# A change to a kernel

A Trainium2 kernel in raw Bass for eight cores. Each change is traced through the code before it is run; then its result is given, and at the end why.

## The inputs

From the reference program:

~~~python
D_MODEL = 1024
BATCH = 16
SEQ = 4096
DEPTH = 1
DEC_BATCH = 8
DEC_SEQ = 16
PAST_LEN = 4096
N_ATT_HEADS = 8
HEAD_DIM = 64
ATT_DIM = N_ATT_HEADS * HEAD_DIM
N_CONV_GROUPS = 8
CONV_DIM = N_CONV_GROUPS * HEAD_DIM
CONV_WIDTH = 3
D_FF = 4 * D_MODEL
Q_BLOCK = 128
NORM_EPS = 1e-6
PROJ_DIM = 3 * ATT_DIM + N_ATT_HEADS + 3 * CONV_DIM
ATT_SCALE = HEAD_DIM ** -0.5
def setup_inputs(seed: int = 0) -> dict:
    key = jax.random.key(seed)
    ks = jax.random.split(key, 24)
    def nrm(k, shape, scale=1.0):
        return jax.random.normal(k, shape, jnp.float32) * scale
    return {
        'x_prompt': nrm(ks[0], (BATCH, SEQ, D_MODEL)),
        'x_sample': nrm(ks[1], (DEC_BATCH, DEC_SEQ, D_MODEL)),
        'cache_k': nrm(ks[2], (DEPTH, DEC_BATCH, PAST_LEN, N_ATT_HEADS, HEAD_DIM)),
        'cache_v': nrm(ks[3], (DEPTH, DEC_BATCH, PAST_LEN, N_ATT_HEADS, HEAD_DIM)),
        'cache_logf': jax.nn.log_sigmoid(3.0 + nrm(ks[4], (DEPTH, DEC_BATCH, PAST_LEN, N_ATT_HEADS))),
        'cache_conv': nrm(ks[5], (DEPTH, DEC_BATCH, CONV_WIDTH - 1, CONV_DIM), 0.5),
        'c_prompt': nrm(ks[6], (BATCH, D_MODEL)),
        'c_sample': nrm(ks[7], (DEC_BATCH, D_MODEL)),
        'w_ada': nrm(ks[8], (DEPTH, D_MODEL, 6 * D_MODEL), 0.2 * D_MODEL ** -0.5),
        'b_ada': nrm(ks[9], (DEPTH, 6 * D_MODEL), 0.01),
        'g_norm1': 1.0 + nrm(ks[10], (DEPTH, D_MODEL), 0.05),
        'g_norm2': 1.0 + nrm(ks[11], (DEPTH, D_MODEL), 0.05),
        'w_in': nrm(ks[12], (DEPTH, D_MODEL, PROJ_DIM), D_MODEL ** -0.5),
        'b_f': 3.0 + nrm(ks[13], (DEPTH, N_ATT_HEADS), 0.5),
        'w_conv': nrm(ks[14], (DEPTH, CONV_WIDTH, CONV_DIM), CONV_WIDTH ** -0.5),
        'g_attn_out': 1.0 + nrm(ks[15], (DEPTH, ATT_DIM), 0.05),
        'g_conv_out': 1.0 + nrm(ks[16], (DEPTH, CONV_DIM), 0.05),
        'w_out': nrm(ks[17], (DEPTH, D_MODEL, D_MODEL), D_MODEL ** -0.5),
        'w_up': nrm(ks[18], (DEPTH, D_MODEL, D_FF), D_MODEL ** -0.5),
        'w_down': nrm(ks[19], (DEPTH, D_FF, D_MODEL), D_FF ** -0.5),
        'w_ada_final': nrm(ks[20], (D_MODEL, 2 * D_MODEL), 0.2 * D_MODEL ** -0.5),
        'b_ada_final': nrm(ks[21], (2 * D_MODEL,), 0.01),
        'g_final': 1.0 + nrm(ks[22], (D_MODEL,), 0.05),
    }
~~~

## The kernel

This version passes the check below. Parts that the changes do not touch are left out, as marked.

~~~python
import contextlib
import numpy as np
import concourse.bass as bass
import concourse.mybir as mybir
from concourse.bass_utils import run_bass_kernel_spmd
F32 = mybir.dt.float32
BF16 = mybir.dt.bfloat16
AF = mybir.ActivationFunctionType
ALU = mybir.AluOpType
D = 1024
NH = 8
HD = 64
ATT = 512
CONV = 512
DFF = 4096
PROJ = 3080
EPS = 1e-6
# ... lines 18 to 23 stand in the diff
class Group:
    def __init__(self, idx, si, g, ntok, hist, first, last):
        self.idx, self.si, self.g = idx, si, g
# ... lines 27 to 72 left out
class Plan:
    def __init__(self, groups, PT):
        self.groups = groups
        self.bank, self.ordinal, self.before = {}, {}, {}
# ... lines 77 to 80 left out
        self.blocks, self.block_of = [], {}
        self.order = {}
        NG = len(groups)
        n = ntri = noff = nfac = 0
        for G in groups:
            i = G.idx
            self.step0[i], self.tri0[i], self.off0[i], self.fac0[i] = n, ntri, noff, nfac
            n += len(G.steps)
# ... lines 89 to 94 stand in the diff
        for v in range(8):
            self.use(("mc", v))
        for it in range(-1, NG + 1):
            A = groups[it] if 0 <= it < NG else None
            B = groups[it - 1] if it >= 1 else None
            C = groups[it + 1] if it + 1 < NG else None
            if it >= 0:
                self.order[it] = phase1_order(A, B)
                if B is not None:
                    for b in range(8):
                        self.block(("up", it - 1, b), ("up", it - 1, b * 4 + 3))
                for kind, s in self.order[it]:
                    if kind == "qk":
                        self.use(("SA", it, s), 2 * ((self.step0[it] + s) % 2), False)
# ... lines 109 to 167 left out
    def use(self, key, bank=None, counted=True):
        if bank is None:
            bank = self.ring % 4
            self.ring += 1
        self.bank[key], self.ordinal[key] = bank, self.count[bank]
        self.before[key] = self.latest[bank]
        self.latest[bank] = key
        if counted:
            self.count[bank] += 1
    def block(self, key, last_use):
        self.block_of[key] = len(self.blocks)
        self.blocks.append((key, last_use))
def build_program(cfg):
    S = cfg["S"]
    NSEQ = cfg["NSEQ"]
    PAST = cfg["P"]
    T = cfg["T"]
    PT = PAST // 128
# ... lines 186 to 193 left out
    cvec = din("cvec", [4, D])
# ... lines 195 to 199 left out
    w_ada = din("w_ada", [D, 6 * D])
    b_ada = din("b_ada", [6 * D])
    g1 = din("g1", [D])
    g2 = din("g2", [D])
    w_in = din("w_in", [D, PROJ])
    b_f = din("b_f", [NH])
    w_conv = din("w_conv", [3, CONV])
    g_att = din("g_att", [ATT])
    g_conv = din("g_conv", [CONV])
    w_out = din("w_out", [D, D])
    w_up = din("w_up", [D, DFF])
    w_down = din("w_down", [DFF, D])
    w_adaf = din("w_adaf", [D, 2 * D])
# ... lines 213 to 224 left out
    win_b = dscr("win_b", [D, PROJ], BF16)
    wout_b = dscr("wout_b", [3, D, D], BF16)
    modd = dscr("modd", [4, 8 * D], F32)
    wup_b = dscr("wup_b", [D, DFF], BF16)
    wdn_b = dscr("wdn_b", [DFF, D], BF16)
    groups = []
# ... lines 231 to 235 left out
    for s_ in range(1, NSEQ):
        add_groups(s_)
    NG = len(groups)
    plan = Plan(groups, PT)
    c0_ = 3 * ATT + NH
    in_col = {"q": 0, "k": ATT, "v": 2 * ATT, "b": c0_, "c": c0_ + CONV, "u": c0_ + 2 * CONV}
    def group(it):
        return groups[it] if 0 <= it < NG else None
    def x_rows(G):
        return xs if G.sample else xp[G.si]
    def out_rows(G):
        return (ys, ks, vs, lfs, convs) if G.sample else (yp[G.si], kp[G.si], vp[G.si], lfp[G.si], convp[G.si])
    stack = contextlib.ExitStack()
    def sbuf(name, shape, dt):
        return stack.enter_context(nc.sbuf_tensor(name, list(shape), dt))
    def view(t, off, shape, dt):
        es = 2 if dt == BF16 else 4
        n = int(np.prod(shape[1:]))
        ap = t[:, off // 4:(off + n * es) // 4]
        if dt != F32:
            ap = ap.bitcast(dt)
        if len(shape) == 3:
            ap = ap.rearrange("p (a b) -> p a b", b=shape[2])
# ... lines 259 to 270 stand in the diff
    kfacB = sbuf("kfacB", [128, maxtiles, NH], BF16)
    dfac = sbuf("dfac", [128, 4, NH, 4], F32)
    cfac = sbuf("cfac", [128, 4, 4], F32)
    wring = sbuf("wring", [128, 3, 8, 512], BF16)
    u1 = sbuf("u1", [128, 8200], F32)
    aT = view(u1, 0, [128, 32, GW], BF16)
    modr = u1[0:4, 0:8 * D]
    kst = view(u1, 0, [128, 4, ATT], F32)
    vst = view(u1, 8192, [128, 4, ATT], F32)
    ycv = view(u1, 16384, [128, 4, GW], F32)
# ... lines 281 to 291 stand in the diff
    Pr = view(xpr, 0, [128, 4, 2, GW], BF16)
    hT = sbuf("hT", [128, 8, GW], BF16)
    h0r = sbuf("h0r", [128, 2 * D], F32)
    h0 = view(h0r, 0, [128, 4, D], BF16)
    sqa = view(h0r, 0, [128, 4, GW], BF16)
    sqc = sbuf("sqc", [128, 4, GW], BF16)
    mTr = sbuf("mTr", [128, 2 * D], F32)
    mT = view(mTr, 0, [128, 8, GW], BF16)
    qT = sbuf("qT", [128, 4, GW], BF16)
# ... lines 301 to 308 stand in the diff
    lfst = sbuf("lfst", [128, 4, NH], F32)
    flx = sbuf("flx", [128, 4, NH], F32)
    identF = sbuf("identF", [128, 128], F32)
# ... lines 312 to 317 left out
    gcol = sbuf("gcol", [128, 3, 8], F32)
    wflb = sbuf("wflb", [128, 8, NH], BF16)
    wcv = sbuf("wcv", [128, 4, 3], F32)
    bfb = sbuf("bfb", [128, NH], F32)
    cT = sbuf("cT", [128, 8, 4], F32)
# ... lines 323 to 326 left out
    EPSC, SSP, LNP, RSP, SSF, LNF, RSF, SSN, LNN, RSN, STL, STR = 0, 4, 8, 12, 16, 20, 24, 28, 32, 36, 40, 48
    def sem(name):
# ... lines 329 to 342 stand in the diff
    s_hPD, s_hPA, s_hND, s_hNA = sem("hP_dve"), sem("hP_act"), sem("hN_dve"), sem("hN_act")
    s_flx, s_fle, s_fll, s_lf = sem("flx_sum"), sem("flx_exp"), sem("flx_ln"), sem("lf_made")
    s_lfz, s_ft, s_fc, s_kd, s_ko, s_kf = (sem("lfst_zeroed"), sem("Ftok_made"), sem("F_chain"), sem("kfac_diff"),
                                           sem("kfac_off_diff"), sem("kfac_made"))
    s_dd, s_df, s_cf = sem("dfac_diff"), sem("dfac_made"), sem("cfac_made")
    s_q, s_k, s_kT, s_v, s_Vr = sem("q_made"), sem("kst_made"), sem("kT_made"), sem("vst_made"), sem("Vr_made")
    d_lf, d_k, d_v, d_cv = sem("lf_out"), sem("k_out"), sem("v_out"), sem("conv_out")
    s_P, s_tri, s_fac, s_Vs = sem("P_made"), sem("P_masked"), sem("P_factored"), sem("Vs_made")
    s_back, s_off, s_offs, s_pair = sem("pv_step_done"), sem("off_tiles_done"), sem("acc_rescaled"), sem("pair_done")
    s_ll, s_rec, s_att, s_sqa = sem("L_log"), sem("L_recip"), sem("att_made"), sem("att_squares")
    s_r, s_aT, s_dnr, s_dn, s_x2 = (sem("relu_made"), sem("aT_made"), sem("down_block_read"), sem("down_scaled"),
                                    sem("x2_made"))
    s_sl, s_sr = sem("group_norm_ln"), sem("group_norm_rstd")
    s_sqF, s_lnF, s_rsF, s_ym, s_y = (sem("x2_squares"), sem("x2_ln"), sem("x2_rstd"), sem("y_scaled"), sem("y_made"))
    d_y = [sem("y_out%d" % i) for i in range(4)]
    s_o, s_sqN, s_lnN, s_rsN, s_h0N = sem("x1_sums"), sem("x1_squares"), sem("x1_ln"), sem("x1_rstd"), sem("h0N_made")
    s_u, s_cu0, s_cu, s_ch, s_y1, s_y2, s_y3, s_z, s_sqc = (
        sem("u_made"), sem("cu_head"), sem("cu_made"), sem("chist_made"), sem("conv1"), sem("conv2"), sem("conv3"),
        sem("z_made"), sem("conv_squares"))
    d_ck, d_cvb, d_lfc, d_cconv = [sem("ck_in%d" % i) for i in range(4)], sem("cache_v_in"), sem("clf_in"), sem("cconv_in")
    s_lcj, s_lc, s_ckT = sem("cache_F_step"), sem("cache_F"), sem("ckT_made")
    ntl0 = [int(v) for v in np.cumsum([0] + [G.ntl for G in groups])]
    tiles_before = [[sum(G.ntl > tl for G in groups[:i]) for tl in range(4)] for i in range(NG + 1)]
# ... lines 366 to 371 stand in the diff
            return s_mc, i + 1
        if k == "fl":
# ... lines 374 to 384 left out
        if k == "S" or k == "SA":
# ... lines 386 to 413 left out
    def bank(key):
        return psum[:, plan.bank[key], :]
    def claim(e, key):
        old = plan.before[key]
        if old is not None:
            e.wait_ge(*freed(old))
    def written(e, key):
        e.wait_ge(full[plan.bank[key]], plan.ordinal[key] + 1)
    def filled(ins, key):
# ... lines 423 to 432 stand in the diff
        i = G.idx
        hl, j = G.steps[a - plan.step0[i]]
# ... lines 435 to 437 left out
        elif j == G.j0 - 1:
            e.wait_ge(s_off, plan.off0[i] + hl + 1)
        else:
            e.wait_ge(s_back, plan.step0[i] - 4 * i - plan.off0[i] + hl * (G.nk - 1 - has_off) + j + 1 - (has_off if j >= G.j0 else 0))
    def heads_made(i, cc):
        return 4 * sum(not G.sample for G in groups[:i]) + cc + 1
    def pe_program(e):
# ... lines 445 to 455 left out
        def values(A, s):
# ... lines 457 to 465 left out
            if j >= j0:
                e.wait_ge(s_tri, plan.tri0[i] + hl * A.ntl + j - j0 + 1)
                if j < nk - 1:
                    e.wait_ge(s_fac, plan.fac0[i] + hl * (A.ntl - 1) + j - j0 + 1)
                if j == j0 and j0 > 0:
                    e.wait_ge(s_offs, 2 * (plan.off0[i] + hl) + 2)
# ... lines 472 to 516 left out
        def h_transposes(name, G, b):
# ... lines 518 to 524 left out
            filled(ins, key)
        def projection(name, G, s):
            for p in range(4):
                key = (name, G.idx, p)
                claim(e, key)
                for c in range(8):
                    ins = mm(bank(key)[:, 0:G.W], wring[:, s, c, p * 128:(p + 1) * 128], hT[:, c, 0:G.W], c == 0, c == 7)
                filled(ins, key)
        def projection_tile(name, G, s, tl):
            key = (name, G.idx, tl)
            claim(e, key)
            for c in range(8):
# ... lines 537 to 542 stand in the diff
            key = ("ada", v)
            claim(e, key)
            for c in range(8):
                ins = mm(bank(key)[0:4, :], sT[:, c, :], wring[:, s, c, :], c == 0, c == 7)
            filled(ins, key)
        for v in range(8):
            key = ("mc", v)
            claim(e, key)
            e.wait_ge(s_modr, 2 * v + 2)
            for c in range(8):
                ins = e.transpose(bank(key)[:, c * 4:c * 4 + 4], modr[:, v * D + c * 128:v * D + (c + 1) * 128],
                                  identF[0:4, 0:4])
            filled(ins, key)
        for it in range(-1, NG + 1):
            A, B, C = group(it), group(it - 1), group(it + 1)
            if it >= 0:
                if A is not None:
# ... lines 560 to 562 left out
                    if A.sample:
                        e.wait_ge(s_ckT, PT)
# ... lines 565 to 579 left out
            if A is not None:
# ... lines 581 to 584 left out
                for w, sq in enumerate((sqa, sqc)):
                    for c in range(4):
                        for tl in range(A.ntl):
                            col = 4 * w + tl
# ... lines 589 to 600 left out
            if C is not None:
# ... lines 602 to 619 left out
                if i == 0:
                    e.wait_ge(d_wfl, 16)
# ... lines 622 to 665 left out
    def act_program(e):
        def ssq(src, G, tl, ss, ln, rs, n, s_sq, s_ln, s_rs):
            TW = G.TW
            e.activation(h0[0:TW, tl, :], src, AF.Square, accum_out=small[0:TW, ss + tl:ss + tl + 1]).then_inc(s_sq, 1)
# ... lines 670 to 674 left out
        def modulated(name, G, b, sc, sh, s_h):
            key = (name, G.idx, b)
            written(e, key)
            for cc in range(2):
# ... lines 679 to 686 stand in the diff
            A, B, C = group(it), group(it - 1), group(it + 1)
            for kind, s in plan.order[it] if it >= 0 else ():
                if kind == "tn" and s % 2 == 1:
                    modulated("tn", B, s, 2, 3, s_hNA)
                elif kind == "qk":
                    hl, j = A.steps[s]
                    W = A.W
                    a = plan.step0[it] + s
# ... lines 695 to 698 left out
                    written(e, ("S", it, s))
                    b = plan.bank["SA", it, s]
                    e.activation(Pr[0:TWk, a % 4, :, c0:W], psum[0:TWk, b:b + 2, c0:W], AF.Exp,
                                 scale=ATT_SCALE).then_inc(s_P, 1)
                elif kind == "pv" and A.steps[s][1] == A.nk - 1:
                    hl, W = A.steps[s][0], A.W
                    e.wait_ge(s_pair, 4 * it + hl + 1)
                    if hl > 0:
                        e.wait_ge(s_att, 4 * it + hl)
# ... lines 708 to 713 stand in the diff
                def by_tile(t, c):
                    return t[0:TW, c:c + 8].rearrange("p (a b) -> p a b", b=4)[:, :, 0:A.ntl]
# ... lines 716 to 734 left out
            for p in range(4):
                if C is not None:
                    written(e, ("q", C.idx, p))
                    e.copy(qT[:, p, 0:C.W], bank(("q", C.idx, p))[:, 0:C.W]).then_inc(s_q, 1)
# ... lines 739 to 747 stand in the diff
                    e.copy(cu[:, cc, 2:2 + C.W], bank(("u", i, cc))[:, 0:C.W]).then_inc(s_u, 1)
                for tl in range(ntl):
                    written(e, ("k", i, tl))
# ... lines 751 to 753 left out
                for tl in range(ntl):
                    written(e, ("v", i, tl))
# ... lines 756 to 762 left out
                if C.j0 > 0:
                    e.wait_ge(s_ko, plan.off0[i] // 4 + 1)
# ... lines 765 to 772 left out
    def dve_program(e):
        def down_out(B, half):
            for tl in range(B.ntl):
# ... lines 776 to 779 left out
                e.tensor_tensor(tmp[0:B.TW, m % 2, :], bank(("dn", B.idx, half, tl))[0:B.TW, :],
                                modb[0:B.TW, 2, half * 512:half * 512 + 512], ALU.mult).then_inc(s_dn, 1)
        def modulated(name, G, b, sc, sh, s_h):
            key = (name, G.idx, b)
            written(e, key)
            for cc in range(2):
                c = 2 * b + cc
                e.tensor_scalar(hT[:, c, 0:G.W], bank(key).bitcast(BF16)[:, cc * 512:cc * 512 + G.W],
                                modc[:, G.si, sc, c:c + 1], modc[:, G.si, sh, c:c + 1], ALU.mult, ALU.add).then_inc(s_h, 1)
        def first_norm(C, tiles):
            for tl in tiles:
                n = ntl0[C.idx] + tl
                e.wait_ge(s_rsP, n + 1)
                e.tensor_scalar(h0[0:C.TW, tl, :], xin[0:C.TW, n % 2, :], small[0:C.TW, RSP + tl:RSP + tl + 1], None,
                                ALU.mult).then_inc(s_h0P, 1)
# ... lines 795 to 797 left out
        def attended(A, hl):
            e.wait_ge(s_rec, 4 * A.idx + hl + 1)
            e.tensor_tensor(mT[:, hl, 0:A.W], bank(("O", A.idx, hl))[:, 0:A.W], rec[:, 0:A.W], ALU.mult).then_inc(s_att, 1)
        def rescale(A, hl):
            i, W, ntl = A.idx, A.W, A.ntl
            pw = min(W, 128)
            e.wait_ge(s_off, plan.off0[i] + hl + 1)
            for acc in (("O", i, hl), ("L", i, hl)):
                t = bank(acc)[:, 0:W].rearrange("p (t c) -> p t c", c=pw)
                e.tensor_tensor(t, t, cfac[:, hl, 0:ntl].unsqueeze(2).to_broadcast([128, ntl, pw]), ALU.mult).then_inc(s_offs, 1)
        def decay(A, s):
            hl, j = A.steps[s]
            a, t = plan.step0[A.idx] + s, j - A.j0 + 1
            blk = Pr[:, a % 4, :, t * 128:GW].rearrange("p q (i c) -> p q i c", c=128)
            e.wait_ge(s_P, a + 1)
            e.tensor_tensor(blk, blk, dfac[:, t, 2 * hl:2 * hl + 2, t:4].unsqueeze(3).to_broadcast([128, 2, 4 - t, 128]),
                            ALU.mult).then_inc(s_fac, 1)
        def relu(B, f):
            m = 32 * B.idx + f
            if m >= 4:
# ... lines 818 to 824 stand in the diff
        e.reciprocal(ctmp[:, :, :], ctmp[:, :, :]).then_inc(s_silu, 1)
        e.wait_ge(s_silu, 2)
        e.tensor_tensor(sT[:, :, :], cT[:, :, :], ctmp[:, :, :], ALU.mult).then_inc(s_silu, 1)
        for v in range(16):
            e.wait_ge(d_brow[v % 2], 16 * (v // 2 + 1))
            written(e, ("ada", v))
            e.tensor_tensor(modr[:, v * 512:(v + 1) * 512], bank(("ada", v))[0:4, :], brow[:, v % 2, :],
                            ALU.add).then_inc(s_modr, 1)
            if v == 7 or v == 13:
                first_norm(groups[0], (0, 1) if v == 7 else (2, 3))
        for v in range(8):
            written(e, ("mc", v))
            e.tensor_copy(modcol[:, v, :, :], bank(("mc", v))[:, 0:32].rearrange("p (c s) -> p c s", s=4)).then_inc(s_mc, 1)
        e.wait_ge(s_modr, 16)
        e.scalar_tensor_tensor(modr[:, 7 * D:8 * D], modr[:, 7 * D:8 * D], 1.0, gfrow, ALU.add, ALU.mult).then_inc(s_arow, 1)
        e.wait_ge(s_mc, 8)
        for s_ in range(3):
            for dst, scv, gi in ((0, 1, 0), (2, 4, 1)):
                e.scalar_tensor_tensor(modc[:, s_, dst, :], modcol[:, scv, :, s_], 1.0, gcol[:, gi, :], ALU.add,
                                       ALU.mult).then_inc(s_modc, 1)
            for dst, srcv in ((1, 0), (3, 3)):
                e.tensor_copy(modc[:, s_, dst, :], modcol[:, srcv, :, s_]).then_inc(s_modc, 1)
# ... lines 847 to 858 stand in the diff
                waiting = None
                for kind, s in plan.order[it]:
# ... lines 861 to 866 left out
                    elif kind == "pv":
# ... lines 868 to 872 left out
                            rescale(A, hl)
                        if j == A.nk - 1:
# ... lines 875 to 880 stand in the diff
                if waiting is not None:
                    attended(A, waiting)
            if B is not None:
                if groups[it - 1].first:
                    e.wait_ge(d_modb, 16 * 3 * (1 + sum(G.first for G in groups[:it - 1])))
                down_out(B, 0)
# ... lines 887 to 892 stand in the diff
                i, W, TW, ntl, j0, nk = C.idx, C.W, C.TW, C.ntl, C.j0, C.nk
                n0 = ntl0[i]
                if C.sample:
                    written(e, ("cG",))
                    for j in range(PT):
                        if j > 0:
                            e.wait_ge(s_lcj, j)
                        e.tensor_tensor(Eend[:, j + 1, :], bank(("cG",))[:, j * NH:(j + 1) * NH], Eend[:, j, :],
                                        ALU.add).then_inc(s_lc if j == PT - 1 else s_lcj, 1)
                    e.wait_ge(s_lc, 1)
                    written(e, ("cF",))
# ... lines 904 to 909 stand in the diff
                                      bank(("ck", j)).rearrange("p (a t) -> p a t", t=128)).then_inc(s_ckT, 1)
                written(e, ("fl", i))
                for tl in range(ntl):
                    ins = e.tensor_tensor(flx[0:TW, tl, :], bank(("fl", i))[0:TW, tl * NH:(tl + 1) * NH], bfb[0:TW, :], ALU.add)
# ... lines 914 to 920 left out
                e.tensor_scalar(lfst[0:TW, 0:ntl, :], flx[0:TW, 0:ntl, :], -1.0, None, ALU.mult).then_inc(s_lf, 1)
            def final_scaled(tiles):
                for tl in tiles:
                    if B is not None and tl < B.ntl:
                        e.wait_ge(s_rsF, ntl0[it - 1] + tl + 1)
                        e.scalar_tensor_tensor(xres[0:B.TW, tl, :], xres[0:B.TW, tl, :], small[0:B.TW, RSF + tl:RSF + tl + 1],
                                               modb[0:B.TW, 0, :], ALU.mult, ALU.mult).then_inc(s_ym, 1)
# ... lines 928 to 948 left out
            if C is not None:
                for cc in range(4):
                    e.wait_ge(s_u, 4 * i + cc + 1)
                    written(e, ("c", i, cc))
                    e.tensor_tensor(cu[:, cc, 2:2 + W], bank(("c", i, cc))[:, 0:W], cu[:, cc, 2:2 + W], ALU.mult).then_inc(s_cu, 1)
                if C.sample:
                    e.wait_ge(d_cconv, 16 * 8)
                for cc in range(4):
# ... lines 957 to 959 left out
                    e.tensor_scalar(ycv[:, cc, 0:W], cu[:, cc, 0:W], wcv[:, cc, 0:1], None, ALU.mult).then_inc(s_y1, 1)
                for cc in range(4):
                    e.wait_ge(s_y1, 4 * i + cc + 1)
                    e.scalar_tensor_tensor(ycv[:, cc, 0:W], cu[:, cc, 1:1 + W], wcv[:, cc, 1:2], ycv[:, cc, 0:W], ALU.mult,
                                           ALU.add).then_inc(s_y2, 1)
                for cc in range(4):
# ... lines 966 to 971 stand in the diff
                    e.tensor_copy(kT[:, :, j * 128:j * 128 + TW],
# ... lines 973 to 978 stand in the diff
                        m = 2 * ntl0[it] + half * A.ntl + tl
                        if half == 0:
                            e.wait_ge(d_y[tl], 16 * tiles_before[it][tl])
                        e.wait_ge(d_xr[m % 4], 16 * (m // 4 + 1))
                        x1 = xres[0:TWa, tl, half * 512:half * 512 + 512]
                        written(e, ("ot", it, half, tl))
                        e.scalar_tensor_tensor(x1, bank(("ot", it, half, tl))[0:TWa, :], small[0:TWa, STR + tl:STR + tl + 1],
                                               xrs[0:TWa, m % 4, :], ALU.mult, ALU.add).then_inc(s_o, 1)
                        e.wait_ge(s_o, 2 * m + 1)
                        written(e, ("ob", it, half, tl))
                        e.scalar_tensor_tensor(x1, bank(("ob", it, half, tl))[0:TWa, :], small[0:TWa, STR + 4 + tl:STR + 5 + tl],
                                               x1, ALU.mult, ALU.add).then_inc(s_o, 1)
                for tl in range(A.ntl):
                    e.wait_ge(s_rsN, ntl0[it] + tl + 1)
                    e.tensor_scalar(h0[0:TWa, tl, :], xres[0:TWa, tl, :], small[0:TWa, RSN + tl:RSN + tl + 1], None,
                                    ALU.mult).then_inc(s_h0N, 1)
            if C is not None:
# ... lines 996 to 999 left out
                for cc in range(4):
                    e.wait_ge(s_y3, 4 * i + cc + 1)
                    written(e, ("b", i, cc))
                    e.tensor_tensor(mT[:, 4 + cc, 0:W], bank(("b", i, cc))[:, 0:W], ycv[:, cc, 0:W], ALU.mult).then_inc(s_z, 1)
    def pool_program(e):
        def cast(dst, src, c0, n, sem_):
            e.dma_start(out=dst[:, c0:c0 + n], in_=src[:, c0:c0 + n]).then_inc(sem_, 16)
# ... lines 1007 to 1012 left out
        def scaled_values(A, s):
# ... lines 1014 to 1018 left out
            e.tensor_tensor(Vs[0:TWk, a % 4, :].rearrange("p (q d) -> p q d", d=64),
                            Vr[0:TWk, j, hl * 128:hl * 128 + 128].rearrange("p (q d) -> p q d", d=64),
                            kfac[0:TWk, j, 2 * hl:2 * hl + 2].unsqueeze(2).to_broadcast([TWk, 2, 64]),
                            ALU.mult).then_inc(s_Vs, 1)
        def masked(A, s):
            hl, j = A.steps[s]
            a, c0 = plan.step0[A.idx] + s, (j - A.j0) * 128
            TWk = A.TW if j == A.nk - 1 else 128
            e.wait_ge(s_P, a + 1)
            blk = Pr[0:TWk, a % 4, :, c0:c0 + A.TW]
            e.tensor_tensor(blk, blk, triB[0:TWk, 0:A.TW].unsqueeze(1).to_broadcast([TWk, 2, A.TW]), ALU.mult).then_inc(s_tri, 1)
# ... lines 1030 to 1036 stand in the diff
        e.wait_ge(s_misc, 3)
        e.tensor_copy(identB[:, :], identF[:, :])
        e.tensor_copy(triB[:, :], triF[:, :]).then_inc(s_misc, 1)
        e.tensor_copy(onesB[:, :], onesF[:, 0:2]).then_inc(s_misc, 1)
# ... lines 1041 to 1058 stand in the diff
            if it >= 0:
                waiting = None
# ... lines 1061 to 1068 left out
                for kind, s in plan.order[it]:
# ... lines 1070 to 1081 left out
                    elif s % 8 == 7:
# ... lines 1083 to 1085 left out
                        e.tensor_tensor(aT[:, f, 0:B.W], r, r, ALU.mult).then_inc(s_aT, 1)
                        if waiting is not None:
                            att_squares(A, waiting)
# ... lines 1089 to 1096 stand in the diff
                                in_=cv[q * r * 128:(q + 1) * r * 128, :].rearrange("(t p) n -> p t n", p=128)).then_inc(d_cvb, 16)
            def final_shifted(tiles):
                for tl in tiles:
                    if B is not None and tl < B.ntl:
                        e.wait_ge(s_ym, ntl0[it - 1] + tl + 1)
                        y = xres[0:B.TW, tl, :]
                        e.tensor_tensor(y, y, modb[0:B.TW, 1, :], ALU.add).then_inc(s_y, 1)
# ... lines 1104 to 1107 left out
            if C is not None:
                i, W, TW = C.idx, C.W, C.TW
                if not C.sample:
                    e.wait_ge(s_u, 4 * i + 1)
                    for cc in range(4):
                        if C.first:
                            e.memset(cu[:, cc, 0:2], 0.0).then_inc(s_cu0, 1)
# ... lines 1115 to 1120 stand in the diff
                    e.wait_ge(d_cv, 16 * 8 * sum(G.last for G in groups[:i]))
                for cc in range(4):
                    e.wait_ge(s_cu, 4 * i + cc + 1)
# ... lines 1124 to 1140 stand in the diff
            if old[0] == "dnr":
                if old[3] < 3:
                    e.wait_ge(s_dnr, 6 * old[1] + 3 * old[2] + old[3] + 1)
                else:
                    written(e, ("dn", old[1], old[2], groups[old[1]].ntl - 1))
            else:
                written(e, old)
            e.dma_start(out=wring[:, n % 3, :, :], in_=src.rearrange("(c p) n -> p c n", p=128)).then_inc(d_w[n % 3], 16)
# ... lines 1149 to 1156 left out
        def load_x_again(A, half, tl):
            m = 2 * ntl0[A.idx] + half * A.ntl + tl
            if m >= 4:
                e.wait_ge(s_o, 2 * (m - 4) + 1)
            e.dma_start(out=xrs[0:A.TW, m % 4, :],
                        in_=x_rows(A)[A.t0 + tl * 128:A.t0 + tl * 128 + A.TW, half * 512:half * 512 + 512]).then_inc(d_xr[m % 4], 16)
        def load_mod_rows(si):
            for dst, v in ((0, 7), (1, 6), (2, 5)):
                e.dma_start(out=modb[:, dst, :], in_=modd[si, v * D:(v + 1) * D].partition_broadcast(128)).then_inc(d_modb, 16)
        def conv_out(G):
            e.wait_ge(s_ch, 4 * G.idx + 4)
            conv_dst = out_rows(G)[4]
            for j_ in range(2):
# ... lines 1170 to 1184 stand in the diff
        for v in range(16):
            src = b_ada[v * 512:(v + 1) * 512] if v < 12 else b_adaf[(v - 12) * 512:(v - 11) * 512]
            if v == 12:
                load_x(-1, groups[0], 2)
# ... lines 1189 to 1204 stand in the diff
                for b in range(8):
                    if it == 1 and b % 4 == 0:
                        e.wait_ge(d_cup[b // 4], 16)
# ... lines 1208 to 1213 stand in the diff
                        e.wait_ge(d_cdn[half], 16)
                    block(("dn", it - 1, half, oc), wdn_b[oc * 1024:(oc + 1) * 1024, half * 512:(half + 1) * 512])
# ... lines 1216 to 1227 left out
            if C is not None and C.sample:
                written(e, ("dn", it - 1, 1, B.ntl - 1))
                e.dma_start(out=lfc, in_=clf.rearrange("(t p) h -> p t h", p=128)).then_inc(d_lfc, 16)
                for j in range(PT):
                    if j >= 4:
                        written(e, ("ck", j - 4))
# ... lines 1234 to 1239 stand in the diff
                in_block("q")
                in_block("u")
# ... lines 1242 to 1248 left out
            if C is not None:
                in_block("c")
                if C.sample:
                    written(e, ("u", C.idx, 3))
                    for j_ in range(2):
                        for cc in range(4):
                            e.dma_start(out=cu[:, cc, j_:j_ + 1], in_=cconv[j_, cc * 128:(cc + 1) * 128].rearrange("(p o) -> p o", o=1),
                                        allow_slow_non_contiguous=True).then_inc(d_cconv, 16)
                in_block("k")
            def y_out(tiles):
                for tl in tiles:
                    if B is not None and tl < B.ntl:
# ... lines 1261 to 1277 stand in the diff
                in_block("b")
        nt = ntl0[NG]
# ... lines 1280 to 1285 left out
    with nc.Block() as block:
        @block.tensor
        def _(e):
            pe_program(e)
        @block.scalar
# ... lines 1291 to 1304 left out
def make_in_map(inp, core, cfg):
    NSEQ = cfg["NSEQ"]
    f = lambda a: np.ascontiguousarray(np.asarray(a, dtype=np.float32))
    cvec = np.zeros((4, D), np.float32)
    cvec[0:NSEQ] = inp["c_prompt"][core * NSEQ:(core + 1) * NSEQ]
    cvec[2] = inp["c_sample"][core]
# ... lines 1311 to 1327 left out
def kernel(**inputs):
# ... lines 1329 to 1334 left out
    S, T = cfg["S"], cfg["T"]
# ... lines 1336 to 1348 left out
~~~

## The check

Each version is built for the chip and then run in the instruction-level simulator with its race detector on. The run must end, and the outputs must be finite and agree with the reference within bounds. A version can fail by a data race, a semaphore race, a deadlock, NaN or inf, wrong values, a read of memory that it has not written, or a refusal by the build. The simulator fills memory that was never written with NaN and refuses most reads of bytes that still belong to an earlier tile.

## Change 1, to the kernel above

~~~diff
--- before.py
+++ after.py
@@ -18,6 +18,7 @@
 ATT_SCALE = HD ** -0.5
 NCORES = 8
 GW = 512
+CAST_BLOCKS = 22
 LOOK = 3
 PAIR_FILL = 14
 OFF_FILL = 9
@@ -89,6 +90,7 @@
             ntri += 4 * G.ntl
             nfac += 4 * (G.ntl - 1)
             noff += 4 if G.j0 else 0
+        self.use(("vc",))
         for v in range(16):
             self.block(("ada", v), ("ada", v))
             self.use(("ada", v))
@@ -259,12 +261,11 @@
         elif len(shape) == 4:
             ap = ap.rearrange("p (a b c) -> p a b c", b=shape[2], c=shape[3])
         return ap
-    maxtiles = max(S // 128, PT + 1)
-    rawK = sbuf("rawK", [128, max(8192, maxtiles * 256)], F32)
-    rawV = sbuf("rawV", [128, max(8192, maxtiles * 256)], F32)
+    maxtiles = max(S // 128, PT + 1, 33)
+    rawK = sbuf("rawK", [128, maxtiles * 256], F32)
+    rawV = sbuf("rawV", [128, maxtiles * 256], F32)
     kT = view(rawK, 0, [128, 4, maxtiles * 128], BF16)
     Vr = view(rawV, 0, [128, maxtiles, ATT], BF16)
-    wo32 = view(rawK, 0, [128, 8, D], F32)
     Ftok = sbuf("Ftok", [128, maxtiles, NH], F32)
     Eend = sbuf("Eend", [128, maxtiles + 1, NH], F32)
     kfac = sbuf("kfac", [128, maxtiles, NH], F32)
@@ -281,11 +282,20 @@
     cu = view(u1, 24576, [128, 4, GW + 2], F32)
     lfc = view(u1, 16384, [128, PT, NH], F32)
     xraw = sbuf("xraw", [128, 4 * D], F32)
-    wob = [view(rawV, 0, [128, 8, D], BF16), view(rawV, 16384, [128, 8, D], BF16), view(xraw, 0, [128, 8, D], BF16)]
+    seg = maxtiles * 256
+    wo32 = [view(rawV, 8192 + 4096 * c, [128, D], F32) for c in range(6)]
+    wo32 += [view(rawK, c * seg + 2048, [128, D], F32) for c in range(2)]
+    wsp = sbuf("wsp", [128, D], BF16)
+    wob = [[view(xraw, 2048 * c, [128, D], BF16) for c in range(8)],
+           [view(rawK, c * seg + 6144, [128, D], BF16) for c in range(2)]
+           + [view(rawK, (2 + c // 3) * seg + 2048 + 2048 * (c % 3), [128, D], BF16) for c in range(6)],
+           [wsp[:, :]] + [view(rawV, 8192 + 4096 * c, [128, D], BF16) for c in range(6)]
+           + [view(rawK, 2048, [128, D], BF16)]]
     xres = view(xraw, 0, [128, 4, D], F32)
     brow = xraw[0:4, 0:1024].rearrange("p (a b) -> p a b", b=512)
     modcol = view(xraw, 4096, [128, 8, 8, 4], F32)
     gfrow = xraw[0:4, 2048:3072]
+    vrow = xraw[0:68, 3200:3328]
     xpr = sbuf("xpr", [128, 2 * D], F32)
     xin = view(xpr, 0, [128, 2, D], F32)
     xrs = view(xpr, 0, [128, 4, 512], F32)
@@ -301,8 +311,8 @@
     tmpr = sbuf("tmpr", [128, 1024], F32)
     tmp = view(tmpr, 0, [128, 2, 512], F32)
     rbuf = view(tmpr, 0, [128, 4, GW], BF16)
-    gt1b = [view(mTr, 0, [128, D], F32), view(mTr, 4096, [128, D], F32), view(tmpr, 0, [128, D], F32)]
     modb = sbuf("modb", [128, 3, D], F32)
+    gt1b = [modb[:, s_, :] for s_ in range(3)]
     rec = sbuf("rec", [128, GW], F32)
     Vs = sbuf("Vs", [128, 4, 128], BF16)
     small = sbuf("small", [128, 64], F32)
@@ -329,14 +339,16 @@
         return stack.enter_context(nc.semaphore(name))
     full = [sem("full%d" % b) for b in range(8)]
     s_const, s_misc, s_eps = sem("consts_made"), sem("pool_setup"), sem("eps_made")
-    d_col, d_wfl, d_brow = sem("columns_in"), sem("wfl_in"), [sem("brow_in%d" % i) for i in range(2)]
+    d_vrow, s_cT, s_cols = sem("vector_rows_in"), sem("cT_made"), sem("columns_made")
+    d_col, d_wfl, d_brow = sem("rows_in"), sem("wfl_in"), [sem("brow_in%d" % i) for i in range(2)]
     d_cin = {name: sem("win_cast_" + name) for name in "quckvb"}
     d_cup, d_cdn = [sem("wup_cast%d" % i) for i in range(2)], [sem("wdn_cast%d" % i) for i in range(2)]
     d_wa = [sem("ada_in%d" % i) for i in range(3)]
     d_w = [sem("wring_in%d" % i) for i in range(3)]
     s_silu, s_ce, s_modr, s_mc, s_modc = sem("silu"), sem("c_exp"), sem("modr"), sem("modcol"), sem("modc_made")
-    s_arow, d_modd, d_gt1, d_wo, s_fold, d_wob = (sem("A_row"), sem("mod_rows_out"), sem("gt1_in"), sem("wout_in"),
-                                                  sem("wout_scaled"), sem("wout_out"))
+    s_arow, d_modd, d_gt1o, d_gt1, d_wo, s_fold = (sem("A_row"), sem("mod_rows_out"), sem("gt1_out"), sem("gt1_in"),
+                                                   sem("wout_in"), sem("wout_scaled"))
+    d_wob = [sem("wout_out%d" % i) for i in range(3)]
     d_modb = sem("mod_rows_in")
     d_xp, d_xr = [sem("x_in%d" % i) for i in range(2)], [sem("x_again%d" % i) for i in range(4)]
     s_sqP, s_lnP, s_rsP, s_h0P = sem("xP_squares"), sem("xP_ln"), sem("xP_rstd"), sem("h0P_made")
@@ -366,6 +378,8 @@
     def freed(key):
         k = key[0]
         i = key[1] if len(key) > 1 else 0
+        if k == "vc":
+            return s_cols, 1
         if k == "ada":
             return s_modr, i + 1
         if k == "mc":
@@ -423,10 +437,10 @@
         ins.then_inc(full[plan.bank[key]], 1)
     def block_in(e, key):
         n = plan.block_of[key]
-        if n < 16:
+        if n < CAST_BLOCKS:
             e.wait_ge(d_wa[n % 3], 16 * (n // 3 + 1))
         else:
-            e.wait_ge(d_w[n % 3], 16 * ((n - 16) // 3 + 1))
+            e.wait_ge(d_w[n % 3], 16 * ((n - CAST_BLOCKS) // 3 + 1))
         return n % 3
     def step_out(e, a):
         G = next(G for G in reversed(groups) if plan.step0[G.idx] <= a)
@@ -537,6 +551,9 @@
                 ins = mm(bank(key)[0:G.TW, :], hT[:, c, tl * 128:tl * 128 + G.TW], wring[:, s, c, :], c == 0, c == 7)
             filled(ins, key)
         e.wait_ge(s_const, 1)
+        e.wait_ge(d_vrow, 16 * 6)
+        claim(e, ("vc",))
+        filled(e.transpose(bank(("vc",))[:, 0:68], vrow, identF[0:68, 0:68]), ("vc",))
         e.wait_ge(s_silu, 3)
         for v in range(16):
             s = block_in(e, ("ada", v))
@@ -679,8 +696,11 @@
                 c = 2 * b + cc
                 e.activation(hT[:, c, 0:G.W], bank(key).bitcast(BF16)[:, cc * 512:cc * 512 + G.W], AF.Identity,
                              bias=modc[:, G.si, sh, c:c + 1], scale=modc[:, G.si, sc, c:c + 1]).then_inc(s_h, 1)
-        e.dma_start(out=wo32, in_=w_out.rearrange("(c p) n -> p c n", p=128)).then_inc(d_wo, 16)
-        e.wait_ge(d_col, 16 * 13)
+        def wout_out(s_):
+            for c in range(8):
+                e.wait_ge(s_fold, 8 * s_ + c + 1)
+                e.dma_start(out=wout_b[s_, c * 128:(c + 1) * 128, :], in_=wob[s_][c]).then_inc(d_wob[s_], 16)
+        e.wait_ge(s_cT, 1)
         e.activation(ctmp[:, :, :], cT[:, :, :], AF.Exp, scale=-1.0).then_inc(s_ce, 1)
         e.wait_ge(s_eps, 1)
         for it in range(-1, NG + 1):
@@ -708,6 +728,9 @@
                     e.activation(rec[:, 0:W], bank(("L", it, hl))[:, 0:W], AF.Ln).then_inc(s_ll, 1)
                     e.wait_ge(s_ll, 4 * it + hl + 1)
                     e.activation(rec[:, 0:W], rec[:, 0:W], AF.Exp, scale=-1.0).then_inc(s_rec, 1)
+            if it == 1:
+                wout_out(1)
+                wout_out(2)
             if A is not None:
                 written(e, ("st", it))
                 TW = A.TW
@@ -739,9 +762,12 @@
                 if B is not None and p < B.ntl:
                     e.wait_ge(s_x2, 2 * ntl0[it - 1] + B.ntl + p + 1)
                     ssq(xres[0:B.TW, p, :], B, p, SSF, LNF, RSF, D, s_sqF, s_lnF, s_rsF)
+            if it == 0:
+                wout_out(0)
             if C is not None:
                 n0 = ntl0[i]
                 if i == 0:
+                    e.wait_ge(d_gt1o, 16)
                     e.wait_ge(d_modd, 16)
                 for cc in range(4):
                     written(e, ("u", i, cc))
@@ -818,7 +844,15 @@
                 e.wait_ge(s_aT, m - 3)
             written(e, ("up", B.idx, f))
             e.tensor_scalar(rbuf[:, m % 4, 0:B.W], bank(("up", B.idx, f))[:, 0:B.W], 0.0, None, ALU.max).then_inc(s_r, 1)
-        e.wait_ge(d_col, 16 * 13)
+        def wout_scaled(s_, c):
+            if s_ == 2:
+                e.wait_ge(s_fold, 16 + c)
+            e.scalar_tensor_tensor(wob[s_][c], wo32[c], gcol[:, 2, c:c + 1], gt1b[s_], ALU.mult, ALU.mult).then_inc(s_fold, 1)
+        written(e, ("vc",))
+        e.tensor_copy(cT[:, :, :], bank(("vc",))[:, 36:68].rearrange("p (s c) -> p c s", c=8)).then_inc(s_cT, 1)
+        e.tensor_copy(gcol[:, :, :].rearrange("p a b -> p (a b)"), bank(("vc",))[:, 0:24])
+        e.tensor_copy(wcv[:, :, :], bank(("vc",))[:, 24:36].rearrange("p (j c) -> p c j", c=4)).then_inc(s_cols, 1)
+        e.wait_ge(d_col, 16 * 2)
         e.wait_ge(s_ce, 1)
         e.tensor_scalar(ctmp[:, :, :], ctmp[:, :, :], 1.0, None, ALU.add).then_inc(s_silu, 1)
         e.wait_ge(s_silu, 1)
@@ -847,12 +881,6 @@
         e.wait_ge(s_modc, 12)
         e.wait_ge(s_const, 1)
         first_modulated(groups[0])
-        e.wait_ge(d_gt1, 16 * 3)
-        e.wait_ge(d_wo, 16)
-        for s_ in range(3):
-            for c in range(8):
-                e.scalar_tensor_tensor(wob[s_][:, c, :], wo32[:, c, :], gcol[:, 2, c:c + 1], gt1b[s_], ALU.mult,
-                                       ALU.mult).then_inc(s_fold, 1)
         for it in range(-1, NG + 1):
             A, B, C = group(it), group(it - 1), group(it + 1)
             if it >= 0:
@@ -875,6 +903,8 @@
                             waiting = hl
                     elif s % 8 == 7:
                         relu(B, s // 8)
+                        if it == 1 and 6 <= s // 8 < 22:
+                            wout_scaled(1 + (s // 8 - 6) // 8, (s // 8 - 6) % 8)
                         if waiting is not None:
                             attended(A, waiting)
                             waiting = None
@@ -887,6 +917,11 @@
             if C is not None and it >= 0:
                 first_norm(C, range(C.ntl))
                 first_modulated(C)
+            if it == 0:
+                e.wait_ge(d_gt1, 16 * 3)
+                e.wait_ge(d_wo, 16 * 8)
+                for c in range(8):
+                    wout_scaled(0, c)
             if B is not None:
                 down_out(B, 1)
             if C is not None:
@@ -904,6 +939,9 @@
                     e.tensor_tensor(Ftok[:, 0:PT, :], bank(("cF",))[:, 0:PT * NH].rearrange("p (t h) -> p t h", h=NH),
                                     Eend[:, 0:PT, :], ALU.add).then_inc(s_lc, 1)
                     e.wait_ge(s_lc, 2)
+                    if it == 1:
+                        e.wait_ge(d_wob[1], 16 * 8)
+                        e.wait_ge(d_wob[2], 16 * 8)
                     for j in range(PT):
                         written(e, ("ck", j))
                         e.tensor_copy(kT[:, :, j * 128:(j + 1) * 128],
@@ -966,6 +1004,9 @@
                     e.wait_ge(s_y2, 4 * i + cc + 1)
                     e.scalar_tensor_tensor(ycv[:, cc, 0:W], cu[:, cc, 2:2 + W], wcv[:, cc, 2:3], ycv[:, cc, 0:W], ALU.mult,
                                            ALU.add).then_inc(s_y3, 1)
+                if it == 1:
+                    e.wait_ge(d_wob[1], 16 * 8)
+                    e.wait_ge(d_wob[2], 16 * 8)
                 for tl in range(ntl):
                     j = j0 + tl
                     written(e, ("kt", i, tl))
@@ -973,6 +1014,8 @@
                                   bank(("kt", i, tl)).rearrange("p (a t) -> p a t", t=128)[:, :, 0:TW]).then_inc(s_kT, 1)
             if A is not None:
                 TWa = A.TW
+                if it == 0:
+                    e.wait_ge(d_wob[0], 16 * 8)
                 e.wait_ge(s_sr, it + 1)
                 for half in range(2):
                     for tl in range(A.ntl):
@@ -1030,7 +1073,19 @@
         def att_squares(A, hl):
             e.wait_ge(s_att, 4 * A.idx + hl + 1)
             e.tensor_tensor(sqa[:, hl, 0:A.W], mT[:, hl, 0:A.W], mT[:, hl, 0:A.W], ALU.mult).then_inc(s_sqa, 1)
+        def ada_block(v):
+            src = w_ada[:, v * 512:(v + 1) * 512] if v < 12 else w_adaf[:, (v - 12) * 512:(v - 11) * 512]
+            if v >= 3:
+                written(e, ("ada", v - 3))
+            e.dma_start(out=wring[:, v % 3, :, :], in_=src.rearrange("(c p) n -> p c n", p=128)).then_inc(d_wa[v % 3], 16)
+        def first_block(name):
+            n = plan.block_of[name, 0]
+            written(e, plan.blocks[n - 3][1])
+            e.dma_start(out=wring[:, n % 3, :, :], in_=w_in[:, in_col[name]:in_col[name] + 512].rearrange(
+                "(c p) n -> p c n", p=128)).then_inc(d_wa[n % 3], 16)
         e.memset(onesF[:, :], 1.0).then_inc(s_misc, 1)
+        for v in range(3):
+            ada_block(v)
         e.wait_ge(s_misc, 1)
         e.affine_select(identF[:, :], onesF[:, :], [[-1, 128]], ALU.is_equal, 0.0, base=0, channel_multiplier=1).then_inc(s_misc, 1)
         e.affine_select(triF[:, :], onesF[:, :], [[1, 128]], ALU.is_ge, 0.0, base=0, channel_multiplier=-1).then_inc(s_misc, 1)
@@ -1041,18 +1096,11 @@
         e.memset(Eend[:, 0, :], 0.0)
         e.memset(small[:, :], EPS).then_inc(s_eps, 1)
         e.memset(cfac[:, :, :], 0.0).then_inc(s_const, 1)
+        for v in range(3, 16):
+            ada_block(v)
         e.dma_start(out=wflb[:, :, :], in_=w_in[:, 3 * ATT:3 * ATT + NH].rearrange("(c p) n -> p c n", p=128)).then_inc(d_wfl, 16)
-        for v in range(16):
-            src = w_ada[:, v * 512:(v + 1) * 512] if v < 12 else w_adaf[:, (v - 12) * 512:(v - 11) * 512]
-            if v >= 3:
-                written(e, ("ada", v - 3))
-            e.dma_start(out=wring[:, v % 3, :, :], in_=src.rearrange("(c p) n -> p c n", p=128)).then_inc(d_wa[v % 3], 16)
-        for name in "quckvb":
-            cast(win_b, w_in, in_col[name], 512, d_cin[name])
-        for half in range(2):
-            cast(wup_b, w_up, half * 2048, 2048, d_cup[half])
-        for half in range(2):
-            cast(wdn_b, w_down, half * 512, 512, d_cdn[half])
+        for name in "quckv":
+            first_block(name)
         e.wait_ge(s_misc, 5)
         for it in range(-1, NG + 1):
             A, B, C = group(it), group(it - 1), group(it + 1)
@@ -1089,8 +1137,14 @@
                             waiting = None
                 if waiting is not None:
                     att_squares(A, waiting)
+            if it == 0:
+                for half in range(2):
+                    cast(wdn_b, w_down, half * 512, 512, d_cdn[half])
             if C is not None and C.sample:
                 e.wait_ge(s_pair, 4 * (it + 1))
+                if it == 1:
+                    e.wait_ge(d_wob[1], 16 * 8)
+                    e.wait_ge(d_wob[2], 16 * 8)
                 for q in range(4):
                     r = PT // 4
                     e.dma_start(out=Vr[:, q * r:(q + 1) * r, :],
@@ -1115,6 +1169,12 @@
                         else:
                             e.wait_ge(s_ch, 4 * (i - 1) + cc + 1)
                             e.tensor_copy(cu[:, cc, 0:2], chist[:, cc, :]).then_inc(s_cu0, 1)
+            if it == -1:
+                first_block("b")
+                for c in range(8):
+                    e.dma_start(out=wo32[c], in_=w_out[c * 128:(c + 1) * 128, :]).then_inc(d_wo, 16)
+                for name in "quckvb":
+                    cast(win_b, w_in, in_col[name], 512, d_cin[name])
             final_shifted((1, 2, 3))
             if C is not None:
                 if C.first and i > 0:
@@ -1124,17 +1184,21 @@
                     if not C.sample:
                         e.wait_ge(s_cu0, heads_made(i, cc))
                     e.tensor_copy(chist[:, cc, :], cu[:, cc, W:W + 2]).then_inc(s_ch, 1)
-                if i == 0:
-                    e.wait_ge(d_wob, 16 * 3)
+                if it == 1:
+                    e.wait_ge(d_wob[1], 16 * 8)
+                    e.wait_ge(d_wob[2], 16 * 8)
                 for tl in range(C.ntl):
                     e.wait_ge(s_v, ntl0[i] + tl + 1)
                     e.tensor_copy(Vr[0:TW, C.j0 + tl, :], vst[0:TW, tl, :]).then_inc(s_Vr, 1)
                 for cc in range(4):
                     e.wait_ge(s_z, 4 * i + cc + 1)
                     e.tensor_tensor(sqc[:, cc, 0:W], mT[:, 4 + cc, 0:W], mT[:, 4 + cc, 0:W], ALU.mult).then_inc(s_sqc, 1)
+                if it == -1:
+                    for half in range(2):
+                        cast(wup_b, w_up, half * 2048, 2048, d_cup[half])
     def sp_program(e):
-        def col(dst, src):
-            e.dma_start(out=dst, in_=src.rearrange("(c p) -> p c", p=128), allow_slow_non_contiguous=True).then_inc(d_col, 16)
+        def rows_in(r, n, src):
+            e.dma_start(out=vrow[r:r + n, :], in_=src).then_inc(d_vrow, 16)
         def block(key, src):
             n = plan.block_of[key]
             old = plan.blocks[n - 3][1]
@@ -1170,15 +1234,13 @@
                 for cc in range(4):
                     e.dma_start(out=conv_dst[j_, cc * 128:(cc + 1) * 128].rearrange("(p o) -> p o", o=1),
                                 in_=chist[:, cc, j_:j_ + 1], allow_slow_non_contiguous=True).then_inc(d_cv, 16)
-        col(gcol[:, 0, :], g1)
-        col(gcol[:, 1, :], g2)
-        col(gcol[:, 2, 0:4], g_att)
-        col(gcol[:, 2, 4:8], g_conv)
-        for j_ in range(3):
-            col(wcv[:, :, j_], w_conv[j_])
+        rows_in(36, 32, cvec.rearrange("s (c p) -> (s c) p", p=128))
+        rows_in(0, 8, g1.rearrange("(c p) -> c p", p=128))
+        rows_in(8, 8, g2.rearrange("(c p) -> c p", p=128))
+        rows_in(16, 4, g_att.rearrange("(c p) -> c p", p=128))
+        rows_in(20, 4, g_conv.rearrange("(c p) -> c p", p=128))
+        rows_in(24, 12, w_conv.rearrange("j (c p) -> (j c) p", p=128))
         e.dma_start(out=bfb[:, :], in_=b_f.partition_broadcast(128)).then_inc(d_col, 16)
-        for s_ in range(4):
-            col(cT[:, :, s_], cvec[s_])
         e.dma_start(out=gfrow, in_=g_f.partition_broadcast(4)).then_inc(d_col, 16)
         load_x(-1, groups[0], 0)
         load_x(-1, groups[0], 1)
@@ -1189,16 +1251,14 @@
                 load_x(-1, groups[0], 3)
             if v >= 2:
                 e.wait_ge(s_modr, v - 1)
+            if v == 9:
+                e.dma_start(out=modd[:, 2 * D:3 * D], in_=modr[:, 2 * D:3 * D]).then_inc(d_gt1o, 16)
             e.dma_start(out=brow[:, v % 2, :], in_=src.partition_broadcast(4)).then_inc(d_brow[v % 2], 16)
         e.wait_ge(s_arow, 1)
-        e.dma_start(out=modd[:, :], in_=modr).then_inc(d_modd, 16)
-        e.wait_ge(d_modd, 16)
+        e.dma_start(out=modd[:, 5 * D:8 * D], in_=modr[:, 5 * D:8 * D]).then_inc(d_modd, 16)
+        e.wait_ge(d_gt1o, 16)
         for s_ in range(3):
             e.dma_start(out=gt1b[s_], in_=modd[s_, 2 * D:3 * D].partition_broadcast(128)).then_inc(d_gt1, 16)
-        load_mod_rows(groups[0].si)
-        for s_ in range(3):
-            e.wait_ge(s_fold, 8 * (s_ + 1))
-            e.dma_start(out=wout_b[s_].rearrange("(c p) n -> p c n", p=128), in_=wob[s_]).then_inc(d_wob, 16)
         for it in range(-1, NG + 1):
             A, B, C = group(it), group(it - 1), group(it + 1)
             if B is not None:
@@ -1208,6 +1268,10 @@
                     block(("up", it - 1, b), wup_b[:, b * 512:(b + 1) * 512])
                     if b == 1 and A is not None and A.last:
                         conv_out(A)
+                if it == 1:
+                    e.wait_ge(s_fold, 24)
+                    e.wait_ge(d_modd, 16)
+                    load_mod_rows(B.si)
             def dn(half, oc):
                 if B is not None:
                     if it == 1 and oc == 0:
@@ -1234,6 +1298,8 @@
                     e.dma_start(out=kst[:, j % 4, :], in_=ck[j * 128:(j + 1) * 128, :]).then_inc(d_ck[j % 4], 16)
             def in_block(name):
                 if it == -1:
+                    return
+                if it == 0:
                     e.wait_ge(d_cin[name], 16)
                 block((name, C.idx), win_b[:, in_col[name]:in_col[name] + 512])
             if C is not None:
@@ -1261,17 +1327,22 @@
                         e.wait_ge(s_y, ntl0[it - 1] + tl + 1)
                         e.dma_start(out=out_rows(B)[0][B.t0 + tl * 128:B.t0 + tl * 128 + B.TW, :],
                                     in_=xres[0:B.TW, tl, :]).then_inc(d_y[tl], 16)
+            def out_blocks():
+                if A is not None:
+                    e.wait_ge(d_wob[A.si], 16 * 8)
+                    block(("o", it, 0), wout_b[A.si, :, 0:512])
+                    block(("o", it, 1), wout_b[A.si, :, 512:1024])
+            if C is None:
+                out_blocks()
             y_out((0, 1))
             if C is not None:
                 in_block("v")
             y_out((2, 3))
+            if C is not None:
+                out_blocks()
             if B is not None and A is not None and A.first:
                 load_mod_rows(A.si)
             if A is not None:
-                if it == 0:
-                    e.wait_ge(d_wob, 16 * 3)
-                block(("o", it, 0), wout_b[A.si, :, 0:512])
-                block(("o", it, 1), wout_b[A.si, :, 512:1024])
                 for tl in range(A.ntl):
                     load_x_again(A, 1, tl)
             if C is not None:
~~~

### Trace

1. Hunks in order.
 - `CAST_BLOCKS = 22`; a new PSUM key `("vc",)` ahead of the ada keys.
 - `rawK`/`rawV` sizes; `wo32` and `wob` become lists of 128-row pieces in `rawV`, `rawK`, `xraw` and a new `wsp`; `vrow` sits in `xraw`; `gt1b` aliases `modb`.
 - New semaphores `d_vrow`, `s_cT`, `s_cols`, `d_gt1o`, and three `d_wob`.
 - `freed` and `block_in` are adapted; PE gets one transpose.
 - ACT loses the w_out load and gains `wout_out`.
 - DVE gains three copies from `vc`; the fold moves into it 0 and it 1; `d_wob` waits are added.
 - Pool gets `ada_block` and `first_block`, the w_out loads, and the casts at new places.
 - SP gets `rows_in`, a split modd store, a moved `load_mod_rows` and a moved `out_blocks`.

2. Vector rows. Are all 68 rows written before the transpose? cvec fills 36..67, g1 0..7, g2 8..15, g_att 16..19, g_conv 20..23, w_conv 24..35. That is six DMAs, and PE has `e.wait_ge(d_vrow, 16 * 6)`, the full count. identF precedes `s_const`. Input [68,128], identity [68,68] and output [128,68] in fp32 are legal.
 Columns 3200..3327 miss `gfrow` (2048..3071), `brow` (0..1023) and `modcol` (1024..1279).

3. Reading `vc`. Columns 36..67 are (s c), copied to cT as `p c s`; 0..23 go to gcol in a,b order; 24..35 are (j c), copied to wcv as `p c j`. All match the old layouts.
 The gcol copy has no increment. Is its later DVE read ordered? The Trainium skill's Vector page warns that same-engine read-after-write needs a semaphore. DVE later waits `s_silu` 1 and 2, raised by DVE instructions behind the copy, and many operations intervene before the fold or modc. ACT reads cT after `s_cT`; DVE reads it after `s_ce`, which follows that.

4. Bank shift. `vc` takes ring bank 0, so ada 0 takes bank 1 and ada 3 takes bank 0. Ada 3's claim waits `s_cols` 1, raised after all three reads. Ordinals come from the plan, and every visible access uses `plan.bank`. The uses at 109..167 are left out.
 `d_col` now has two DMAs, bfb and gfrow, and DVE waits 32.

5. Block counters. n=16 is slot 1. Its earlier blocks 1,4,7,10,13 make five, and 16//3+1 is 6. n=21 is slot 0: 0,3,..,18 make seven, and the wait is for 8. n=22 is slot 1 of d_w at 16; 23 is slot 2, 24 slot 0; 25 is slot 1 at 32. These agree with one increment per block.
 Slot reuse: `first_block` waits on block n-3's last use, and SP's block 22 waits on block 19's.

6. Could Pool stall on these? Its order is ada 0..15, wflb, then q,u,c,k,v. If the plan keeps SP's order (unseen), v (n=20) waits for u's last matmul, which needs hT from DVE, weights 16 and 17, and ACT's copies. ACT waits `d_gt1o` and `d_modd`, both issued by SP with no Pool work behind them beyond the constants and the ada loads.
 Block b waits for c's last matmul after the cu memset. c's banks are freed by DVE's multiply, fed by `s_u`. Pool's old program also waited on `s_u` and `s_cu` there. Whether lfst zeroing sits on Pool before that is in omitted lines; nothing printed forms a cycle.

7. modr stores. At v=9 SP has passed `s_modr` 8, so blocks 4 and 5 (columns 2048..3071, exactly 2D:3D) exist. The second store, 5D:8D, follows `s_arow`, raised by a DVE operation after `s_modr` 16. `load_mod_rows` uses rows 7, 6, 5 and gt1 uses 2, so no unwritten modd column is read. u1 is overwritten only after ACT's two waits.

8. Staging addresses. seg = 33·256 = 8448 bytes. kT tiles 0..7 use bytes 0..2047 of each of four segments; Vr tiles 0..7 use bytes 0..8191.
 wo32[0..5] fill rawV 8192..32767 of 33792. wo32[6], wo32[7] fill 2048..6143 of segments 0 and 1; wob[1][0..1] fill 6144..8191 there; wob[1][2..7] fill 2048..8191 of segments 2 and 3. Groups 0 and 1 touch only tiles 0..7, so all is disjoint until C is group 2, at it 1.

9. Set 2 overwrites sources. wob[2][c] covers wo32[c-1]. Fold (2,c) first waits `s_fold` 16+c, meaning (2,c-1) has finished reading: c=0 waits 16, c=4 waits 20, c=7 waits 23. Its own source wo32[c] is untouched. Set 1 read all eight before 16.

10. Fold timing. At it 0 DVE waits d_gt1 48 and d_wo 128, then writes wob[0] over all of xraw. brow, modcol, gfrow and vrow are spent: `s_modr` 16, `s_modc` 12 and the vc read precede. ACT stores pieces after `s_fold` c+1; DVE waits `d_wob[0]` 128 before writing x1 into xres.
 At it 1, f=6..13 gives s_=1 and f=14..21 gives s_=2, eight each. ACT stores after its phase 1. DVE's kT copy and Pool's Vr copy wait d_wob[1] and d_wob[2].

11. modb. SP at it 1 waits `s_fold` 24, then loads over gt1b. Is there a cycle? Relu 21 needs only up blocks, and all eight are issued above the wait; block 7 waits for up 19. DVE's down_out waits d_modb 48, and this load is the first, so the count stands.

12. Casts. `in_block` skips it -1 and waits d_cin at it 0. wup is cast at the end of it -1 and wdn during it 0; SP waits d_cup and d_cdn at it 1. `out_blocks` keeps its place between v and b, and waits d_wob[A.si]. With C absent it precedes y_out, and its slots depend on down matmuls, not on y. load_mod_rows still follows all y_out waits.

13. Space. Growth is wsp, 2048 bytes. Printed allocations through identF come to:
 - rawK and rawV 67584, Ftok through cfac 4304;
 - wring 24576, u1 32800, xraw 16384, wsp 2048;
 - xpr, hT, h0r 24576; sqc 4096, mTr 8192, qT 4096;
 - tmpr 4096, modb 12288, rec 2048, Vs 1024, small 256, lfst and flx 256, identF 512.
 That is 209136 bytes. gcol, wflb, wcv, bfb and cT add about 430. The omitted constants likely add near 2200, giving roughly 211800 against about 208 KiB. It appears to fit, narrowly; the exact total cannot be formed.

14. Weighing. No printed line gives an unordered access or a cycle. The riskiest access is the fold's set 2 writing over wo32, closed by `e.wait_ge(s_fold, 16 + c)`; next come the kT and Vr writes of group 2, closed by the `d_wob` waits. The remaining doubts are the SBUF margin and the omitted Pool and plan lines. The forecast is a pass.

Verdict before the run: it passes the check (chance of passing: 80 in 100).

### Result

The version passed the check.

## Why change 1 passed

A near version failed with a data race:

~~~text
RaceCondition: Single-core race (core 0)
WRITE(rawV) without proper synchronization with prior op READ(rawV) which is DVE instruction #237, but this WRITE is only synchronized with DVE instructions through #234.
Prior Instruction I-38689 : DVE TensorScalarPtr out=[dt.bfloat16@wsp_set:[[1024, 128], [1, 1024]]] in=[dt.float32@rawV_set+2048:[[8448, 128], [1, 1024]], dt.float32@gcol_set+16:[[24, 128], [1, 1]], dt.float32@modb_set+2048:[[3072, 128], [1, 1024]]] op0=AluOpType.mult reverse0=False op1=AluOpType.mult reverse1=False apply_transpose=False is_tensor_scalar_addr=False is_scalar_tensor_tensor=True is_tensor_tensor_scan=False negate_second_output=False  update:S[wout_scaled]++1
[cut]
~~~

From that version to this one:

~~~diff
--- before.py
+++ after.py
@@ -846,4 +846,6 @@
             e.tensor_scalar(rbuf[:, m % 4, 0:B.W], bank(("up", B.idx, f))[:, 0:B.W], 0.0, None, ALU.max).then_inc(s_r, 1)
         def wout_scaled(s_, c):
+            if s_ == 2:
+                e.wait_ge(s_fold, 16 + c)
             e.scalar_tensor_tensor(wob[s_][c], wo32[c], gcol[:, 2, c:c + 1], gt1b[s_], ALU.mult, ALU.mult).then_inc(s_fold, 1)
         written(e, ("vc",))
~~~

The easiest place to break is set 2 of the fold, which stores its results over its own inputs. The list places `wob[2][0]` in `wsp`, and `wob[2][1]` to `wob[2][6]` at `8192 + 4096 * c` in `rawV`, where `wo32[0]` to `wo32[5]` start; `wob[2][7]` starts where `wo32[6]` does. Fold (2,1) therefore writes bytes that fold (2,0) reads.

The near version lacks only `if s_ == 2:` and `e.wait_ge(s_fold, 16 + c)`. Its message describes (2,0) as the prior reader: output `wsp`, input `rawV` at element 2048 (byte 8192, `wo32[0]`), `gcol` at 16, `modb` at 2048 (`gt1b[2]`). The unsynchronised writer is not printed, but the lines that differ guard only the folds of set 2, and of these only fold (2,1) writes those bytes; it is a later DVE instruction whose proven order stops at #234, short of #237.

With the wait, (2,1) starts only at `s_fold` 17, which comes from 16 folds of sets 0 and 1 plus (2,0). The deciding rule comes from the message: program order on DVE is not accepted as ordering an overwrite after a read, so a wait or an explicit drain must. Harm on a chip without the wait was not run; the Vector page says the next op waits for the pipe to empty, but also that this gap is no data-visibility fence and that an op which is not held starts earlier.

The trace in hindsight. The forecast was right, and step 9 decided it: it found the overlap and the wait that orders it, and step 14 ranked it first. One slip in step 9: "wob[2][c] covers wo32[c-1]" holds for c = 1 to 7 only, and there for the first 2048 of the piece's 4096 bytes. For c = 0 the output is `wsp`, so that wait of 16 means set 1 is finished. The other steps' numbers recount correctly: seg 8448, the block waits 6 and 8, the printed allocations 209136 bytes.

Step 13 rested on a guess of "near 2200" bytes for unseen constants; steps 4 and 6 rested on unseen plan and Pool lines. The pass settles that the build fits, that the bank plan holds and that Pool does not stall in the simulator.

To carry over. When a loop's outputs are laid over its own earlier inputs, map each output to the input it overwrites and check for a wait or an explicit drain that covers the instruction that reads that input, even when both run on the Vector engine.
